# A change to a kernel

A Trainium2 kernel in raw Bass. Each change is traced through the code before it is run; then its result is given, and at the end why.

## The inputs

From the reference program:

~~~python
D_MODEL = 2048
BATCH = 1
SEQ = 256
DEPTH = 1
PLE_DIM = 256
MIX_WIDTH = D_MODEL
HG_KEY = 128
HG_VAL = 128
HG_WIDTH = MIX_WIDTH // 2
HG_HEADS = HG_WIDTH // HG_KEY
ATT_HEAD_DIM = 128
ATT_WIDTH = MIX_WIDTH - HG_WIDTH
ATT_HEADS = ATT_WIDTH // ATT_HEAD_DIM
DILATED_BRANCHES = ((128, 1), (512, 4), (2048, 16))
ATT_BLOCK = 128
CHUNK = 64
D_FF = 5632
CONV_WIDTH = 3
EPS = 1e-6
IN_SIZES = (HG_WIDTH, HG_WIDTH, HG_WIDTH, HG_WIDTH, ATT_WIDTH, ATT_WIDTH, ATT_WIDTH)
IN_COLS = sum(IN_SIZES)
MEM_LEN = 256
HEAD_DIM = 128
N_CONV_GROUPS = 4
CONV_W = N_CONV_GROUPS * HEAD_DIM
CONV_K = 31
N_FOX_HEADS = 8
FOX_W = N_FOX_HEADS * HEAD_DIM
N_MEM_HEADS = 4
MEM_W = N_MEM_HEADS * HEAD_DIM
MIX_W = CONV_W + FOX_W + MEM_W
Q_BLOCK = 128
FORGET_BIAS_INIT = 2.0
D_IN = 3 * CONV_W + 4 * FOX_W + N_FOX_HEADS + 2 * MEM_W
_drawn_inputs = setup_inputs
def setup_inputs(seed=0):
    out = dict(first_inputs(seed))
    for name, value in second_inputs(seed + 1).items():
        if name != "x":
            out[name + "_2"] = value
    return out
def setup_inputs(seed=0):
    import zlib
    import numpy as np
    out = dict(_drawn_inputs(seed))
    spreads = {}
    factors = {'conv_b': 3.489,
     'mem_2': 3.391,
     'norm_g_2': 4.972,
     'mem_norm_g_2': 8.0,
     'b_f_2': 64.0,
     'conv_b_2': 39.043,
     'conv_ln_g_2': 42.152,
     'conv_ln_b_2': 171.871,
     'w_mem_kv_2': 3.228}
    for name, (base, spread) in spreads.items():
        noise = np.random.default_rng([zlib.crc32(name.encode()), seed]).standard_normal(out[name].shape)
        drawn = base * np.exp(spread * noise) if base else spread * noise
        out[name] = __import__('jax').numpy.asarray(drawn.astype(out[name].dtype))
    for name, factor in factors.items():
        out[name] = (out[name] * factor).astype(out[name].dtype)
    return out
~~~

## The kernel

This version passes the check below. Parts that the changes do not touch are left out, as marked.

~~~python
from contextlib import ExitStack
import numpy as np
import concourse.bass as bass
from concourse import mybir
F32 = mybir.dt.float32
F32R = mybir.dt.float32r
BF16 = mybir.dt.bfloat16
U8 = mybir.dt.uint8
ALU = mybir.AluOpType
ACT = mybir.ActivationFunctionType
AX_X = mybir.AxisListType.X
P = 128
T = 256
# ... lines 14 to 51 left out
TILES_OUT = KT - 4
TOKEN_CELLS = (KT - TILES_OUT) * P
OUT_PARTS = 3
# ... lines 55 to 79 left out
def build(nc, a, out):
    with ExitStack() as ctx:
# ... lines 82 to 89 left out
        def over(name, region_at, offset, shape, dt=F32):
            return nc.alloc_sbuf_tensor_at(name, shape, dt, offset=region_at + offset)
# ... lines 92 to 113 left out
        cols = sb("cols", [P, 32])
        dummy = sb("dummy", [P, 8])
        x_col = dummy[:, 4:6]
# ... lines 117 to 119 left out
        mult = sb("mult", [P, 3 * P], BF16)
# ... lines 121 to 127 left out
        big_at = at[0]
        big = sb("big", [P, FT, 2 * T], F32R)
        KB = 1024
# ... lines 131 to 176 left out
        mixed = over("mixed", big_at, 64 * KB, [P, KT, T])
        sq1 = over("sq1", big_at, 80 * KB, [P, T])
        mem_again = over("mem_again", big_at, 48 * KB, [P, KT, T])
        first_up = over("first_up", big_at, 82 * KB, [P, 2, T])
        y = over("y", a_at, 0, [P, KT, T])
        p_raw = over("p_raw", a_at, 20 * KB, [P, 2, T])
        sq2 = over("sq2", a_at, 22 * KB, [P, T])
        y_sq = over("y_sq", a_at, 23 * KB, [P, T])
        xs_p = act_a[:, 8:10, :]
        xs_h = big[:, 0:KT, :]
        pe_out = over("pe_out", big_at, 32 * KB, [P, KT, T])
        pg_x = over("pg_x", big_at, 48 * KB, [P, 2, T])
        pg_s = over("pg_s", big_at, 50 * KB, [P, 2, T])
        ahead = over("ahead", big_at, 56 * KB, [P, BW])
        xs_y = big[:, 0:KT, :]
        xs_cv = big[:, 40:44, :]
        w2 = [32 * KB]
        def work2(name, shape):
            t = over(name, big_at, w2[0], shape)
            w2[0] += (int(np.prod(shape[1:])) * 4 + 31) // 32 * 32
            assert w2[0] <= 80 * KB
# ... lines 198 to 206 left out
        wfg_rows = over("wfg_rows", big_at, w2[0], [P, KT, P // 4])
# ... lines 208 to 223 left out
        fox_bias = work2("fox_bias", [P, 3 * P])
        c_wide = over("c_wide", big_at, 24 * KB, [P, HEADS, T])
        sq4 = work2("sq4", [P, 2, T])
        sq3 = sq4[:, 0, :]
        y_parts = (slice(0, 4), slice(4, 8), slice(8, 10), slice(10, 12), slice(12, 14), slice(14, 16))
        h4 = over("h4", a_at, 0, [P, TILES_OUT, T])
        token_sum = over("token_sum", a_at, 12 * KB, [P, TOKEN_CELLS])
        token_sq = over("token_sq", a_at, 14 * KB, [P, TOKEN_CELLS])
# ... lines 232 to 238 stand in the diff
        ps_sc = ctx.enter_context(nc.psum_tensor("ps_sc", [P, 2 * T], F32))
        ps_t = ctx.enter_context(nc.psum_tensor("ps_t", [P, 2 * T], F32))
        bank_a = ctx.enter_context(nc.psum_tensor("bank_a", [P, 2 * T], F32))
        ps_a, ps_cross = bank_a[:, 0:T], bank_a[:, T:T + P]
        bank_b = ctx.enter_context(nc.psum_tensor("bank_b", [P, 2 * T], F32))
        ps_b = bank_b[:, 0:T]
        wide_banks = [ps_lev[:, b, :, :].rearrange("p a b -> p (a b)") for b in range(2)]
        first_outputs = [ps_lev[:, 0, 0, :], ps_lev[:, 1, 0, :], ps_b]
        gate_banks = [wide_banks[1], ps_sc[:, :], ps_t[:, :], wide_banks[1]]
        out_banks = [ps[:, 0, :], ps[:, 1, :], wide_banks[0], ps[:, 1, :]]
        whole_outputs = [ps_lev[:, 0, 0, :], ps_lev[:, 1, 0, :], ps_sc[:, 0:T], ps_t[:, 0:T]]
        tail_banks = [ps[:, 0, :], ps[:, 1, :], ps_t[:, :]]
        pair_banks = [*wide_banks, ps_sc[:, :], ps_t[:, :], bank_b[:, :], ps[:, 0, :], ps[:, 1, :]]
        S = {}
        def s(name):
            if name not in S:
                S[name] = sem(name)
            return S[name]
        once = {name: (kind, n + 1) for kind, names in (
            ("summed", ("x_summed", "x_turned", "mixed_summed", "h1_summed", "mem_summed", "y_summed", "h3_summed", "fl_parts", "fl_ready", "rstd_turned", "uc_summed",
                        "usq_summed", "rest_turned", "tokens_0", "spread_0", "tokens_1", "part_turned_2", "part_turned_0", "part_turned_1")),
# ... lines 260 to 267 stand in the diff
            return s(kind), n
        steps = {name: (kind, n * count) for kind, count, names in (
            ("square_added", KT, ("mixed_acc", "y_acc", "h3_acc", "h4_acc")),
            ("gain_put", KT, ("mixed_gain", "y_gain", "h4_gain")),
            ("residual_made", QUARTERS, ("h1_made", "h2_made")),
            ("tile_high", KT, ("xs_mem_hi", "xs_u_hi")),
            ("quarter_squared", QUARTERS, ("x_squared", "h1_sq")),
        ) for n, name in enumerate(names)}
# ... lines 276 to 288 left out
        def x_part(c):
            return slice(KT + c * KT * T // QUARTERS if c else 0, KT + (c + 1) * KT * T // QUARTERS)
        def x_pair(n):
            return slice(KT + 2 * n * T if n else 0, KT + 2 * (n + 1) * T)
# ... lines 293 to 300 left out
        def split_of(k):
            return next(n for n, (k0, k1) in enumerate(SPLITS) if k0 <= k < k1)
        def landings(i, per, start, j):
            return i * (16 * per // NS) + 16 * ((start + j) // NS + 1)
        def by_tile(t, first, tile, m, inner=1):
            return bass.AP(t.tensor, t.offset + first, [t.ap[0], (tile, 2), (2 * m, P // (2 * m)), (inner, m)])
# ... lines 307 to 310 left out
        def tail_part(c):
            return slice(c * TILES_OUT * P // OUT_PARTS, (c + 1) * TILES_OUT * P // OUT_PARTS)
        def quarter(c):
            return slice(c * KT // QUARTERS, (c + 1) * KT // QUARTERS)
# ... lines 315 to 323 left out
        def _(sp):
            def load(g, source, slot):
                if not (isinstance(g, int) and g <= FIRST):
                    sp.wait_ge(w_used, g - (NS - 1))
                width = source.shape[-1]
                sp.dma_start(stage[:, slot, 0:width], source).then_inc(w_landed[slot], 16)
            def load_run(start, count, source):
                n = count // NS
                with sp.Fori(0, n) as i:
# ... lines 333 to 336 left out
            def constant(dst, name, done="consts_in"):
                full = tuple(slice(None) for _ in dst.shape)
                sp.dma_start(dst[full], a[name]).then_inc(s(done), 16)
            for n, (k0, k1) in enumerate(CHUNKS):
                sp.dma_start(three[:, k0:k1, :, :], a["w_three"][:, k0:k1, :, :]).then_inc(chunk_landed(n), 16)
            load(3, a["w_a"][3 - FIRST], 3)
            load(4, a["w_a"][4 - FIRST], 0)
            sp.dma_start(vec[:, :], a["vec"]).then_inc(s("consts_in"), 16)
# ... lines 345 to 353 left out
            sp.wait_ge(s("mix_done"), HEADS)
            for c in range(2 * QUARTERS):
                load(G_OUT + NS + c, a["w_a"][G_OUT + NS + c - FIRST], (G_OUT + NS + c) % NS)
                if c >= QUARTERS:
                    part = x_part(c - QUARTERS)
                    sp.dma_start(x_in[:, part], a["xT"][:, part]).then_inc(s("later_in"), 16)
            load_run(G_OUT + 3 * NS, G_UP - G_OUT - 3 * NS, a["w_a"][G_OUT + 3 * NS - FIRST:G_UP - FIRST])
            load_run(G_UP, NS, a["w_a"][G_UP - FIRST:G_UP + NS - FIRST])
            sp.dma_start(mem_again[:, :, :], a["memT"]).then_inc(s("later_in"), 16)
            load_run(G_UP + NS, G_DOWN - G_UP - NS, a["w_a"][G_UP + NS - FIRST:G_DOWN - FIRST])
            load_run(G_DOWN, 4, a["w_down"][0:4])
            sp.wait_ge(w_used, G_DOWN)
            sp.dma_start(p_raw[:, :, :], a["pT"]).then_inc(s("side_in"), 16)
# ... lines 367 to 369 left out
            sp.wait_ge(w_hi, G_PG + 1)
            sp.dma_start(ahead[:, :], a["w_b"][G_AHEAD - G_PE]).then_inc(w_landed[G_AHEAD % NS], 16)
            load_run(G_AHEAD + 1, G_CONV + 3 - G_AHEAD, a["w_b"][G_AHEAD + 1 - G_PE:])
            sp.wait_ge(s("h3_ready"), KT)
            sp.dma_start(bias_fox, a["bias_fox"]).then_inc(s("fox_in"), 16)
            sp.dma_start(wfg[:, :, :], a["wfg"]).then_inc(s("fox_in"), 16)
            load_run(G_CONV + 4, G_FOX + 1 - G_CONV, a["w_b"][G_CONV + 4 - G_PE:])
            sp.wait_ge(*event("c_ready"))
            sp.dma_start(a["c_rows"], cc[:, :]).then_inc(s("fox_in"), 16)
            load(G_FOX + 5, a["w_b"][G_FOX + 5 - G_PE], (G_FOX + 5) % NS)
            sp.wait_ge(s("fox_in"), 3 * 16)
            sp.dma_start(c_wide[:, :, :], a["c_rows"].rearrange("(o h) t -> o h t", o=1).to_broadcast([P, HEADS, T])).then_inc(s("fox_in"), 16)
            load_run(G_FOX + 6, G_OUT2 + NS - G_FOX - 6, a["w_b"][G_FOX + 6 - G_PE:G_OUT2 + NS - G_PE])
            sp.dma_start(token_gain[:, :], a["g_tail"].to_broadcast([P, TOKEN_CELLS])).then_inc(s("side_in"), 16)
            load_run(G_OUT2 + NS, N_BLOCKS - G_OUT2 - NS, a["w_b"][G_OUT2 + NS - G_PE:])
            features = slice(0, TILES_OUT * P)
            sp.wait_ge(*event("out_0"))
# ... lines 387 to 399 stand in the diff
        def _(act):
            chain = Chain(act, scalar_step)
            link = chain.link
            def ahead_hi():
                act.wait_ge(w_landed[G_AHEAD % NS], landings(0, NS, G_AHEAD, 0))
                act.wait_ge(w_used, G_AHEAD - NS + 1)
                act.activation(whi[:, G_AHEAD % NS, :], ahead[:, :], ACT.Copy).then_inc(w_hi, 1)
            def hi(start, i, per, j, cells=KT):
                slot = (start + j) % NS
                act.wait_ge(w_landed[slot], landings(i, per, start, j))
                act.activation(whi[:, slot, 0:cells * P], stage[:, slot, 0:cells * P], ACT.Copy).then_inc(w_hi, 1)
            def hi_in_halves(g):
                slot = g % NS
                act.wait_ge(w_landed[slot], landings(0, NS, g, 0))
                act.activation(whi[:, slot, 0:BW // 2], stage[:, slot, 0:BW // 2], ACT.Copy).then_inc(s("part_hi"), 1)
                act.activation(whi[:, slot, BW // 2:], stage[:, slot, BW // 2:], ACT.Copy).then_inc(w_hi, 1)
            def evac(u, b, ahead=0, bank=None, blocks=1):
                act.wait_ge(w_used, u + ahead + 1)
                act.wait_ge(out_free, u + 1)
                act.activation(small[:, b, :], (ps[:, b, :] if bank is None else bank)[:, T:2 * T], ACT.Copy).then_inc(small_ready, blocks)
            def inverse_root(t, waits, done, tables=True):
# ... lines 421 to 424 left out
                act.activation(t, t, ACT.Exp, scale=-0.5).then_inc(done, 1)
            def root_tables():
                act.preload_act_table_set("natural_log_exp_and_others")
            def norm(t, name, sums):
                act.wait_ge(*event(name + "_summed"))
                link(act.activation(t, sums, ACT.Ln, scale=1.0 / D, bias=eps[:, 0:1]))
                act.activation(t, t, ACT.Exp, scale=-0.5).then_inc(event(name + "_norm")[0], 1)
            def split_hi(dst, src, done, scale=1.0):
                act.activation(dst, src, ACT.Copy, scale=scale).then_inc(step(done, 0)[0] if done in steps else s(done), 1)
# ... lines 434 to 437 left out
            act.activation(dummy[:, 1:2], dummy[:, 0:1], ACT.Copy).then_inc(small_ready, FIRST)
# ... lines 439 to 442 left out
            def x_tile_hi(c):
                await_x(act, c)
                act.activation(act_a[:, c, 0:T], h[:, c, :], ACT.Copy, scale=x_gain[:, c:c + 1]).then_inc(s("xs_x_hi"), 1)
            act.wait_ge(s("xg"), WHOLE)
            act.activation(act_a[:, quarter(0), 0:T], xg[:, :, :], ACT.Copy).then_inc(s("xs_x_hi"), 1)
            squared(0)
            for k0, k1 in SPLITS:
# ... lines 450 to 453 left out
                act.activation(three_hi[:, k0:k1, :, :], three[:, k0:k1, :, :], ACT.Copy).then_inc(s("part_hi"), 1)
# ... lines 455 to 457 left out
            act.activation(whi[:, 3, BW // 2:], stage[:, 3, BW // 2:], ACT.Copy).then_inc(s("part_hi"), 1)
            act.activation(whi[:, 3, 0:BW // 2], stage[:, 3, 0:BW // 2], ACT.Copy).then_inc(w_hi, FIRST + 1)
# ... lines 460 to 466 left out
            def attention_turned(n):
                wait(act, "p_turned", n + 1)
                act.activation(pT[:, :], ps_t[:, 0:3 * P], ACT.Copy).then_inc(s("pT_ready"), 1)
            def attention_out(n):
                wait(act, "att_out", n + 1)
                for half, order in ((slice(0, P), slice(0, P)), (slice(P, T), slice(T - 1, P - 1, -1))):
                    act.activation(xs_mix[:, bass.ds(HEADS + n, 1), half], ps_b[:, order].unsqueeze(1), ACT.Copy).then_inc(s("att_hi"), 1)
            def recurrence_out(n):
                wait(act, "o_done", 2 * n + 2)
                act.activation(xs_mix[:, bass.ds(n, 1), 0:T], osb[:, :].unsqueeze(1), ACT.Copy).then_inc(s("o_hi"), 1)
            def tanh(e, x, lin, done, i, scale=1.0):
                wait(act, lin, i + 1)
                act.activation(e[:, :], x[:, :], ACT.Tanh, scale=scale).then_inc(s(done), 1)
            def turned(dst, ready):
                act.wait_ge(s(ready), 1)
                act.activation(dst, ps_t[:, 0:T].rearrange("p (a b) -> p a b", a=2), ACT.Copy).then_inc(s("values_kept"), 1)
            def values_kept(i, u):
# ... lines 484 to 486 left out
                for t in range(2):
                    act.activation(values[:, t, :, :], ps_t[:, t * T:(t + 1) * T].rearrange("p (a b) -> p a b", a=2), ACT.Copy,
                                   scale=x_col[:, t:t + 1]).then_inc(s("values_kept"), 1)
            def attention_exp(i):
                wait(act, "att_max", i + 1)
                act.activation(sm[:, 0:P], sm[:, 0:P], ACT.Exp, bias=cols[:, 2:3]).then_inc(s("att_exp"), 1)
                act.activation(sm[:, P:3 * P], sm[:, P:3 * P], ACT.Exp, bias=cols[:, 3:4]).then_inc(s("att_exp"), 1)
            def cross(i):
                wait(act, "lev_ready", i * 5 + 5)
                act.activation(sT[:, P:2 * P], ps_cross, ACT.Copy).then_inc(s("cross_ready"), 1)
# ... lines 497 to 500 left out
            def first_head():
# ... lines 502 to 512 left out
                act.activation(x_col[:, :], ps_t[:, T:2 * T:P], ACT.Copy).then_inc(event("x_col")[0], 1)
# ... lines 514 to 518 left out
            def second_head():
# ... lines 520 to 525 left out
                act.activation(ones_r[:, :], ones[:, :], ACT.Copy).then_inc(event("ones_rounded")[0], 1)
# ... lines 527 to 542 left out
                act.wait_ge(*event("x_col"))
# ... lines 544 to 601 left out
            for j in range(4):
                act.wait_ge(w_used, U_OUT + j + 1)
                act.wait_ge(out_free, U_OUT + j + 1)
                act.activation(small[:, j % 2, :], out_banks[j][:, T:2 * T], ACT.Copy).then_inc(small_ready, 1)
# ... lines 606 to 631 left out
            def split_gated(pair):
                act.wait_ge(s("gv_done"), pair + 1)
                act.activation(big[:, bass.ds(pair, 1), 0:T], cy[:, 1:2, :], ACT.Copy).then_inc(s("xs_g_hi"), 1)
            def mlp_pairs(i, first=False, last=False):
                for q in range(2):
                    u = U_UP + 4 * i + 2 * q
                    pair = 2 * i + q
                    if first and not q:
                        hi(G_UP, 0, 4, 3)
                        for n, bank in enumerate(wide_banks):
                            act.wait_ge(w_used, u + n + 1)
                            act.wait_ge(out_free, u + n + 1)
                            act.activation(small[:, n, :], bank[:, T:2 * T], ACT.Copy).then_inc(small_ready, 1)
# ... lines 645 to 674 left out
            def down_pair(i, first=False, last=False):
                for j in range(8):
# ... lines 677 to 681 left out
                    if j % 4 == 3:
                        act.wait_ge(w_used, G_DOWN + 8 * i + j + 1)
                        act.wait_ge(out_free, U_DOWN + 2 * i + j // 4 + 1)
                        act.activation(small[:, j // 4, :], ps[:, j // 4, T:2 * T], ACT.Copy).then_inc(small_ready, 1)
# ... lines 686 to 697 left out
            def keep(pairs):
                for p in pairs:
                    o = 2 * p + 1
                    output_made(act, G_PE + o // 8, o % 8, 7, o // 8 * 7)
                    act.activation(pe_out[:, 2 * p:2 * p + 2, :], pair_banks[p % len(pair_banks)].rearrange("p (a b) -> p a b", a=2),
                                   ACT.Copy).then_inc(s("pe_kept"), 1)
            def split_h2(n):
                act.wait_ge(*step("h2_made", n + 1))
                act.activation(xs_h[:, y_parts[n], 0:T], h[:, y_parts[n], :], ACT.Copy).then_inc(s("xs_h_hi"), 1)
# ... lines 707 to 718 left out
            def split_h3(k):
                act.wait_ge(s("h3_ready"), k + 1)
                act.activation(act_a[:, bass.ds(k, 1), 0:T], h[:, bass.ds(k, 1), :], ACT.Copy,
                               scale=column("norm_g_2", k)).then_inc(s("xs_n_hi"), 1)
# ... lines 723 to 741 left out
            for n in range(GROUPS):
# ... lines 743 to 750 left out
                if n == GROUPS - 1:
                    root_tables()
                    act.wait_ge(*event("z_abs"))
                    act.activation(z1[:, :], z1[:, :], ACT.Exp, scale=-1.0).then_inc(event("z_exp")[0], 1)
                    act.wait_ge(*event("z_exp"))
                    act.activation(z1[:, :], z1[:, :], ACT.Ln, bias=1.0).then_inc(event("z_ln")[0], 1)
                act.wait_ge(s("cv_lin"), n + 1)
                act.activation(ce[:, :], cx[:, 1, :], ACT.Tanh, scale=0.5).then_inc(s("cv_sig"), 1)
                if n == 0:
                    hi(G_CONV, 0, 0, 4)
            def fox_turned(n):
                wait(act, "fp_turned", n + 1)
                act.activation(fpT[:, 0:3 * P], ps_t[:, 0:3 * P], ACT.Copy).then_inc(s("fpT_ready"), 1)
            def fox_out(n):
                wait(act, "fo_done", n + 1)
                act.activation(xs_y[:, bass.ds(GROUPS + n, 1), 0:T], fo[:, :].unsqueeze(1), ACT.Copy).then_inc(s("fo_hi"), 1)
# ... lines 767 to 773 left out
            def tap_products(i, j):
# ... lines 775 to 777 left out
                for k in range(GROUPS):
                    act.activation(made[:, k:k + 1, :], upad[:, k:k + 1, bass.ds(4 * i + j, T)], ACT.Copy,
                                   scale=tap_column(4 * i + j, k)).then_inc(s("product_made"), 1)
# ... lines 781 to 794 left out
            def fox_values_kept(gr):
                act.wait_ge(w_used, fox_values_block(gr) + FOX_GROUP)
                wait(act, "fo_ready", gr * FOX_GROUP)
                act.wait_ge(*event("rcol_ready"))
                for t in range(2):
                    act.activation(fvfour[:, t, :], wide_banks[t], ACT.Copy, scale=cols[:, 28 + t:29 + t]).then_inc(s("fvtok_ready"), 1)
            def fox_head(i, before=None):
# ... lines 802 to 817 left out
                act.activation(fge[:, :], fgx[:, :], ACT.Tanh, scale=0.5).then_inc(s("fg_tanh"), 1)
                wait(act, "fox_max", i + 1)
                act.activation(fs[:, 0:P], fs[:, 0:P], ACT.Exp, bias=cols[:, 10:11], accum_out=cols[:, 12:13]).then_inc(s("fox_exp"), 1)
                act.activation(fs[:, P:3 * P], fs[:, P:3 * P], ACT.Exp, bias=cols[:, 11:12], accum_out=cols[:, 13:14]).then_inc(s("fox_exp"), 1)
# ... lines 822 to 826 left out
            def memory_turned(n):
                act.wait_ge(s("mp_turned"), n + 1)
                act.activation(fpT[:, :], ps_t[:, :], ACT.Copy).then_inc(s("mpT_ready"), 1)
            def memory_out(n):
                act.wait_ge(s("mo_done"), n + 1)
                act.activation(xs_y[:, GROUPS + HEADS + n, 0:T], fo[:, :], ACT.Copy).then_inc(s("mo_hi"), 1)
            for n in range(MEM_HEADS):
# ... lines 834 to 843 left out
                for t in range(2):
                    act.activation(fs[:, t * T:t * T + T], ps_sc[:, t * T:t * T + T], ACT.Exp, bias=cols[:, 20 + t:21 + t],
                                   accum_out=cols[:, 22 + t:23 + t]).then_inc(s("mem_exp"), 1)
                act.wait_ge(s("mg_lin"), n + 1)
                act.activation(fge[:, :], fgx[:, :], ACT.Tanh, scale=0.5).then_inc(s("mg_tanh"), 1)
                act.wait_ge(s("mv_turned"), n + 1)
                act.activation(fvtok[:, :, :], ps_b.rearrange("p (a b) -> p a b", a=2), ACT.Copy).then_inc(s("mvtok_ready"), 1)
            act.wait_ge(s("cl_ready"), GROUPS)
            act.activation(usq[:, :, :], uc[:, :, :], ACT.Tanh, scale=0.5).then_inc(event("cl_sig")[0], 1)
            for k in range(GROUPS):
# ... lines 854 to 857 left out
                if k == 0:
                    act.wait_ge(*event("cs_ready"))
                    act.activation(xs_cv[:, :, 0:T], uc[:, :, :], ACT.Copy).then_inc(s("xs_cv_hi"), 1)
# ... lines 861 to 863 left out
                act.activation(usq[:, k, :], sg_c[:, k, :], ACT.Tanh, scale=0.5).then_inc(s("cg_sig"), 1)
# ... lines 865 to 874 left out
            act.wait_ge(*event("rest_turned"))
            act.activation(token_rest[:, :], bank_b[:, :], ACT.Copy).then_inc(event("rest_kept")[0], 1)
            def token_root_made(half, src):
                one = slice(half, half + 1)
                squares = act.activation(token_sq[:, :], src, ACT.Square, accum_out=cols[:, 2 + half:3 + half])
                if half:
                    squares.then_inc(event("squared_1")[0], 1)
                    act.wait_ge(*event("squared_1"))
                else:
                    link(squares)
                act.wait_ge(*event("base_ready"))
# ... lines 886 to 901 stand in the diff
            link = chain.link
            def lo(start, i, per, j, cells=KT):
                dve.wait_ge(w_hi, i * per + (start + j + 1))
                slot = (start + j) % NS
                part = slice(0, cells * P)
                dve.tensor_tensor(wlo[:, slot, part], stage[:, slot, part], whi[:, slot, part].bitcast(F32),
                                  ALU.subtract).then_inc(w_lo, 1)
            def ahead_lo():
# ... lines 910 to 986 left out
            middle, half, ex = cols[:, 16:24], cols[:, 24:32], cols[:, 8:16]
# ... lines 988 to 1009 left out
            def attention_split(n):
                wait(dve, "att_hi", 2 * n + 2)
                for half, order, low in ((slice(0, P), slice(0, P), slice(T, T + P)),
                                         (slice(P, T), slice(T - 1, P - 1, -1), slice(T + P, 2 * T))):
                    dve.tensor_tensor(xs_mix[:, bass.ds(HEADS + n, 1), low], ps_b[:, order].unsqueeze(1),
                                      xs_mix[:, bass.ds(HEADS + n, 1), half].bitcast(F32), ALU.subtract).then_inc(s("att_split"), 1)
# ... lines 1016 to 1050 left out
            def attention_max(i):
# ... lines 1052 to 1056 left out
                dve.tensor_scalar(cols[:, 2:4], cols[:, 0:2], -1.0, None, ALU.mult).then_inc(s("att_max"), 1)
            def attention_weights(i):
# ... lines 1059 to 1063 left out
                dve.tensor_scalar(sm[:, 0:P], sm[:, 0:P], cols[:, 6:7], None, ALU.mult).then_inc(s("p_ready"), 1)
                dve.tensor_scalar(sm[:, P:3 * P], sm[:, P:3 * P], cols[:, 7:8], None, ALU.mult).then_inc(s("p_ready"), 1)
# ... lines 1066 to 1356 left out
            def logits_added():
                dve.wait_ge(*event("fl_parts"))
                dve.tensor_copy(fs[:, 0:T], ps_t[:, 0:T]).then_inc(event("fl_added")[0], 1)
            def logits_bent():
# ... lines 1361 to 1364 left out
                dve.tensor_tensor(z1[:, :], zf[:, :], z1[:, :], ALU.max).then_inc(event("z_abs")[0], 1)
                link(dve.tensor_scalar(zf[:, :], zf[:, :], 0.0, None, ALU.min))
            for n in range(GROUPS):
# ... lines 1368 to 1384 left out
                if n == 1:
# ... lines 1386 to 1388 left out
                    dve.tensor_tensor(wfg_rows[:, :, 0:HEADS], wfg[:, :, :],
                                      column("norm_g_2", 0, KT).unsqueeze(2).to_broadcast([P, KT, HEADS]),
                                      ALU.mult).then_inc(event("wfg_ready")[0], 1)
# ... lines 1392 to 1397 left out
            def forget_gate():
                dve.wait_ge(*event("z_ln"))
                link(dve.tensor_tensor(z2[:, :], z1[:, :], zf[:, :], ALU.subtract))
                dve.tensor_tensor_scan(cc[:, :], one8[:, :], z2[:, :], 0.0, ALU.mult, ALU.add).then_inc(event("c_ready")[0], 1)
# ... lines 1402 to 1409 left out
            def fox_values(gr, before=None):
                for j in range(FOX_GROUP):
                    lo(fox_values_block(gr) + j + 3, 0, 0, 0)
                    if gr == 0 and j == 0:
                        dve.wait_ge(*event("rstd_turned"))
                        dve.tensor_copy(cols[:, 28:30], bank_b[:, 0:T:P]).then_inc(event("rcol_ready")[0], 1)
# ... lines 1416 to 1419 left out
            def fox_head(i, before=None):
# ... lines 1421 to 1439 left out
                dve.tensor_scalar(cols[:, 10:12], cols[:, 8:10], -1.0, None, ALU.mult).then_inc(s("fox_max"), 1)
# ... lines 1441 to 1443 left out
                dve.tensor_scalar(fs[:, 0:P], fs[:, 0:P], cols[:, 14:15], None, ALU.mult).then_inc(s("fp_ready"), 1)
                dve.tensor_scalar(fs[:, P:3 * P], fs[:, P:3 * P], cols[:, 15:16], None, ALU.mult).then_inc(s("fp_ready"), 1)
# ... lines 1446 to 1464 left out
            for n in range(MEM_HEADS):
                u = U_MEM + 2 * n
                if n == 3:
                    dve.wait_ge(*event("usq_summed"))
# ... lines 1469 to 1476 left out
                dve.tensor_scalar(cols[:, 20:22], cols[:, 18:20], -1.0, None, ALU.mult).then_inc(s("mem_max"), 1)
# ... lines 1478 to 1486 left out
                if n == 1:
# ... lines 1488 to 1490 left out
                    dve.tensor_tensor(usq[:, :, :], uc[:, :, :], uc[:, :, :], ALU.mult).then_inc(event("usq_ready")[0], 1)
# ... lines 1492 to 1496 left out
            dve.wait_ge(*event("cl_sig"))
            dve.scalar_tensor_tensor(out=uc[:, :, :], in0=usq[:, :, :], scalar=1.0, in1=uc[:, :, :],
                                     op0=ALU.add, op1=ALU.mult).then_inc(event("cs_ready")[0], 1)
# ... lines 1500 to 1524 left out
            def out2(i, j, ahead):
# ... lines 1526 to 1531 left out
                dve.tensor_tensor(h4[:, bass.ds(k, 1), :], tmp[:, j % 2:j % 2 + 1, :], h[:, bass.ds(k, 1), :],
# ... lines 1533 to 1537 left out
            dve.wait_ge(*event("rest_turned"))
            dve.tensor_scalar(cols[:, 0:2], ps_a[:, 0:2], 1.0 / D, EPS, ALU.mult, ALU.add).then_inc(event("base_ready")[0], 1)
            def first_tokens_scaled():
                dve.wait_ge(*event("spread_0"))
                n = TILES_OUT // OUT_PARTS
                by = ps_sc[:, 0:P].unsqueeze(1).to_broadcast([P, n, P])
                for c in range(OUT_PARTS):
                    made = o_out[:, 0, tail_part(c)].rearrange("p (k t) -> p k t", t=P)
# ... lines 1546 to 1564 stand in the diff
            chain = Chain(pool, pool_step)
            link = chain.link
            def decays(i):
                wait(pool, "fk_ready", i + 1)
                wait(pool, "q_ready", i + 1)
                wait(pool, "lev_ready", i * 5)
                for L in range(LEVELS):
                    m = 2 ** L
# ... lines 1573 to 1609 left out
            def token_norm(i, first=False):
                for q in range(4):
# ... lines 1612 to 1614 left out
                    src = first_up[:, q, :] if first and q < 2 else tmp[:, q % 2, :]
                    pool.tensor_tensor(upb[:, q % 2, 2:T + 2], src, rstd[:, :], ALU.mult).then_inc(s("up_ready"), 1)
# ... lines 1617 to 1644 left out
            def add_tap(i, j):
                made = (sg_c, usq)[j % 2]
                for half in range(2):
                    pair = slice(2 * half, 2 * half + 2)
                    pool.wait_ge(s("product_made"), i * 16 + 4 * j + 2 * half + 2)
                    if not (isinstance(i, int) and j == 1):
                        pool.wait_ge(s("product_added"), i * 8 + 2 * (j - 1) + half - 1)
# ... lines 1652 to 1669 left out
            pool.wait_ge(*event("usq_ready"))
# ... lines 1671 to 1673 left out
            squares_and_gain(TILES_OUT, lambda i: h4[:, bass.ds(i, 1), :], sq4[:, 0:1, :],
                             lambda i: pool.wait_ge(s("h4_ready"), i + 1), "h4", "final_g")
        @block.tensor
        def _(pe):
# ... lines 1678 to 1699 left out
            def turn(dst, src, done, inc=1):
                ins = pe.transpose(dst, src, ident[:, :])
                if inc:
                    ins.then_inc(s(done), 1)
# ... lines 1704 to 1771 left out
            def token_values(start, i, n):
# ... lines 1773 to 1776 left out
                for c in range(KT // 2):
                    k, cell = n * KT // 2 + c, slice(c * T, (c + 1) * T)
                    for t in range(2):
                        half = ps_t[:, t * T:(t + 1) * T]
# ... lines 1781 to 1799 left out
            def attention_value_turned():
                pe.wait_ge(s("av_ready"), 1)
                pe.wait_ge(s("values_kept"), 1)
                pe.wait_ge(*event("x_col"))
# ... lines 1804 to 1851 left out
            def second_head():
# ... lines 1853 to 1869 left out
                pe.wait_ge(*event("ones_rounded"))
# ... lines 1871 to 1906 left out
            first, half = 5, 11
# ... lines 1908 to 1973 left out
            def parts(g, outs, last, per, xs, pairs_from=None):
                pe.wait_ge(w_lo, g + 1)
                for o in outs:
                    if pairs_from is None:
                        place = whole_outputs[o]
                    else:
# ... lines 1980 to 1984 left out
                        place = pair_place(pairs_from + o)
# ... lines 1986 to 2024 left out
            for j in range(2, 2 * GROUPS):
                whole(G_CONV, 0, 0, j, U_CONV + j, j % 2, act_a)
                if j == 2 * GROUPS - 3:
                    pe.wait_ge(*event("wfg_ready"))
# ... lines 2029 to 2032 left out
                if j == 2 * GROUPS - 2:
                    pe.wait_ge(*event("fl_added"))
# ... lines 2035 to 2094 left out
            for n in range(MEM_HEADS):
# ... lines 2096 to 2110 left out
                turn(ps_b[:, 0:P], mkv[:, MEM_HEADS + n, 0:P], None, 0)
                turn(ps_b[:, P:T], mkv[:, MEM_HEADS + n, P:T], "mv_turned")
                if n == 0:
                    column_sums(ps_lev[:, 0, 0, :], [sg_c[:, 2, :]], lambda n: event("uc_sum"), "uc_summed")
                if n == 2:
                    column_sums(ps_lev[:, 1, 0, :], [usq[:, 0, :]], lambda n: event("usq_sum"), "usq_summed")
# ... lines 2117 to 2131 left out
            def tokens(j, half, last=False, part=range(KT // 4)):
                slot = (G_OUT2 + TILES_OUT + j) % NS
                pe.wait_ge(w_lo, G_OUT2 + TILES_OUT + j + 1)
                for c in part:
                    k = j * (KT // 4) + c
                    cell = slice(c * TOKEN_CELLS, (c + 1) * TOKEN_CELLS)
                    x_hi, x_lo = xs_y[:, k, half * P:(half + 1) * P], xs_y[:, k, T + half * P:T + (half + 1) * P]
                    pe.matmul(wide_banks[half], x_hi, whi[:, slot, cell], start=k == 0, stop=False)
                    pe.matmul(wide_banks[half], x_hi, wlo[:, slot, cell], start=False, stop=False)
                    ins = pe.matmul(wide_banks[half], x_lo, whi[:, slot, cell], start=False, stop=k == KT - 1)
                if last:
                    ins.then_inc(event(f"tokens_{half}")[0], 1)
            def root_spread():
                pe.wait_ge(*event("root_0"))
                pe.matmul(ps_sc[:, 0:P], cols[:, 6:7].to_broadcast([P, P]), ident[:, :], start=True, stop=True).then_inc(event("spread_0")[0], 1)
# ... lines 2147 to 2149 left out
            pe.wait_ge(*step("h4_acc", TILES_OUT))
            for half in range(2):
                pe.matmul(ps_a[:, half:half + 1], acc[:, half * P:(half + 1) * P], ones[:, 0:1], start=True, stop=True)
            for n in range(KT - TILES_OUT):
                pe.matmul(wide_banks[1][:, n * P:(n + 1) * P], h[:, TILES_OUT + n, P:T], ident[:, :], start=False, stop=False)
            for n in range(KT - TILES_OUT - 1):
                turn(bank_b[:, n * P:(n + 1) * P], h[:, TILES_OUT + n, 0:P], None, 0)
            turn(bank_b[:, 3 * P:], h[:, KT - 1, 0:P], "summed")
            tokens(2, 0)
            tokens(3, 0, last=True)
            tokens(1, 1)
            tokens(2, 1, part=range(2))
            root_spread()
            tokens(2, 1, part=range(2, 4))
            tokens(3, 1, last=True)
            pe.wait_ge(*step("h4_gain", TILES_OUT))
            n = TILES_OUT // OUT_PARTS
            for c in (2, 0, 1):
                for k in range(n - 1):
                    turn(tail_banks[c][:, k * P:(k + 1) * P], h4[:, c * n + k, P:T], None, 0)
                turn(tail_banks[c][:, (n - 1) * P:], h4[:, c * n + n - 1, P:T], "summed")
def kernel(**inputs):
    import concourse.bacc as bacc
    from concourse.bass_utils import run_bass_kernel_spmd
    f32, b16 = np.float32, mybir.dt.np(BF16)
    get = {n: np.asarray(x) for n, x in inputs.items()}
    def features(x):
        return np.ascontiguousarray(x.T.reshape(-1, P, x.shape[0]).transpose(1, 0, 2))
    def vector(x):
        return x.reshape(-1, P).T
    def blocks(w):
        k, n = w.shape
# ... lines 2182 to 2207 left out
    last = get["w_out_2"][0][:, TILES_OUT * P:].reshape(4, KT // 4, P, TOKEN_CELLS).transpose(0, 2, 1, 3).reshape(4, P, BW)
    w_b = np.concatenate([w_pe, blocks(get["w_pg"][0]), conv, fox, mem, blocks(cv_g), pw, blocks(get["w_out_2"][0][:, :TILES_OUT * P]), last])
# ... lines 2210 to 2252 left out
    first = np.concatenate([tiles, got[0, :, TILES_OUT * P:]], axis=1)
    return np.ascontiguousarray(np.concatenate([first, got[1]], axis=0)).reshape(1, T, D)
~~~

## The check

Each version is built for the chip and then run in the instruction-level simulator with its race detector on. The run must end, and the outputs must be finite and agree with the reference within bounds. A version can fail by a data race, a semaphore race, a deadlock, NaN or inf, wrong values, a read of memory that it has not written, or a refusal by the build. The simulator fills memory that was never written with NaN and refuses most reads of bytes that still belong to an earlier tile.

## Change 1, to the kernel above

~~~diff
--- before.py
+++ after.py
@@ -232,7 +232,7 @@
         o_out = over("o_out", a_at, 16 * KB, [P, 2, D])
         token_gain = over("token_gain", big_at, 80 * KB, [P, TOKEN_CELLS])
         token_rest = over("token_rest", big_at, 82 * KB, [P, TOKEN_CELLS])
-        token_gained = over("token_gained", big_at, 84 * KB, [P, 2, TOKEN_CELLS])
+        token_gained = over("token_gained", big_at, 84 * KB, [P, TOKEN_CELLS])
         assert at[0] <= nc.sbuf_top, at[0] - nc.sbuf_top
         ps = ctx.enter_context(nc.psum_tensor("ps", [P, 2, 2 * T], F32))
         ps_lev = ctx.enter_context(nc.psum_tensor("ps_lev", [P, 2, 2, T], F32))
@@ -260,8 +260,8 @@
             ("mean_square", ("uc_ms",)),
             ("normed", ("x_norm", "mixed_norm", "h1_norm", "mem_norm", "y_norm", "h3_norm", "uc_norm")),
             ("squares_added", ("mem_sum", "uc_sum", "usq_sum")),
-            ("vector_made", ("x_halved", "h1_halved", "wfg_ready", "fl_added", "z_abs", "c_ready", "rcol_ready", "usq_ready", "cs_ready", "base_ready", "token_summed", "gained_0", "gained_1")),
-            ("scalar_made", ("x_col", "ones_rounded", "z_exp", "z_ln", "cl_sig", "rest_kept", "root_0", "out_0", "squared_1", "root_1", "part_out_2", "out_1")),
+            ("vector_made", ("x_halved", "h1_halved", "wfg_ready", "fl_added", "z_abs", "c_ready", "rcol_ready", "usq_ready", "cs_ready", "base_ready", "token_summed", "gained_0")),
+            ("scalar_made", ("x_col", "ones_rounded", "z_exp", "z_ln", "cl_sig", "rest_kept", "root_0", "out_0", "squared_1", "root_1", "part_out_2", "part_out_0", "part_out_1")),
         ) for n, name in enumerate(names)}
         def event(name):
             kind, n = once[name]
@@ -387,13 +387,13 @@
             sp.dma_start(out[0][:, TILES_OUT * P:], o_out[:, 0, TILES_OUT * P:]).then_inc(s("out_done"), 16)
             sp.wait_ge(s("o_ready"), OUT_PARTS)
             sp.dma_start(out[0][:, features], o_out[:, 0, features]).then_inc(s("out_done"), 16)
-            sp.wait_ge(*event("part_out_2"))
-            sp.dma_start(out[1][:, tail_part(2)], o_out[:, 1, tail_part(2)]).then_inc(s("out_done"), 16)
-            sp.wait_ge(s("o_ready"), OUT_PARTS + 1)
-            sp.dma_start(out[1][:, tail_part(0)], o_out[:, 1, tail_part(0)]).then_inc(s("out_done"), 16)
-            sp.wait_ge(*event("out_1"))
+            for n, c in enumerate((2, 0)):
+                sp.wait_ge(s("o_ready"), OUT_PARTS + n + 1)
+                sp.wait_ge(*event(f"part_out_{c}"))
+                sp.dma_start(out[1][:, tail_part(c)], o_out[:, 1, tail_part(c)]).then_inc(s("out_done"), 16)
+            sp.wait_ge(s("o_ready"), OUT_PARTS + 3)
             sp.dma_start(out[1][:, TILES_OUT * P:], o_out[:, 1, TILES_OUT * P:]).then_inc(s("out_done"), 16)
-            sp.wait_ge(s("o_ready"), OUT_PARTS + 2)
+            sp.wait_ge(*event("part_out_1"))
             sp.dma_start(out[1][:, tail_part(1)], o_out[:, 1, tail_part(1)]).then_inc(s("out_done"), 16)
             sp.wait_ge(s("out_done"), (3 + OUT_PARTS) * 16)
         @block.scalar
@@ -886,16 +886,20 @@
                 link(act.activation(cols[:, 4 + half:5 + half], cols[:, 2 + half:3 + half], ACT.Ln, scale=1.0 / D, bias=cols[:, one]))
                 act.activation(cols[:, 6 + half:7 + half], cols[:, 4 + half:5 + half], ACT.Exp, scale=-0.5).then_inc(event(f"root_{half}")[0], 1)
                 act.wait_ge(*event(f"root_{half}"))
-                if half:
-                    act.wait_ge(*event("part_turned_2"))
-                    act.activation(o_out[:, 1, tail_part(2)], tail_banks[2], ACT.Copy, scale=cols[:, 7:8]).then_inc(event("part_out_2")[0], 1)
-                act.wait_ge(*event(f"gained_{half}"))
-                act.activation(o_out[:, half, TILES_OUT * P:], token_gained[:, half, :], ACT.Copy,
-                               scale=cols[:, 6 + half:7 + half]).then_inc(event(f"out_{half}")[0], 1)
+            def last_part_made(c, columns):
+                act.wait_ge(*event(f"part_turned_{c}"))
+                first = tail_part(c).start
+                act.activation(o_out[:, 1, first + columns.start:first + columns.stop], tail_banks[c][:, columns], ACT.Copy,
+                               scale=cols[:, 7:8]).then_inc(event(f"part_out_{c}")[0], 1)
             act.wait_ge(*event("token_summed"))
             token_root_made(0, token_sum[:, :])
+            act.wait_ge(*event("gained_0"))
+            act.activation(o_out[:, 0, TILES_OUT * P:], token_gained[:, :], ACT.Copy, scale=cols[:, 6:7]).then_inc(event("out_0")[0], 1)
             act.wait_ge(*event("tokens_1"))
             token_root_made(1, wide_banks[1])
+            last_part_made(2, slice(T, 2 * T))
+            last_part_made(0, slice(T, 2 * T))
+            last_part_made(1, slice(0, 2 * T))
         @block.vector
         def _(dve):
             chain = Chain(dve, vector_step)
@@ -1546,19 +1550,21 @@
                     dve.tensor_tensor(made, h4[:, c * n:(c + 1) * n, 0:P], by, ALU.mult).then_inc(s("o_ready"), 1)
             def last_tokens_scaled():
                 dve.wait_ge(*event("root_1"))
-                for c in range(OUT_PARTS - 1):
+                for c in (2, 0):
                     dve.wait_ge(*event(f"part_turned_{c}"))
-                    dve.tensor_scalar(o_out[:, 1, tail_part(c)], tail_banks[c], cols[:, 7:8], None, ALU.mult).then_inc(s("o_ready"), 1)
+                    first = tail_part(c).start
+                    dve.tensor_scalar(o_out[:, 1, first:first + T], tail_banks[c][:, 0:T], cols[:, 7:8], None,
+                                      ALU.mult).then_inc(s("o_ready"), 1)
+                dve.scalar_tensor_tensor(out=o_out[:, 1, TILES_OUT * P:], in0=wide_banks[1], scalar=cols[:, 7:8], in1=token_gain[:, :],
+                                         op0=ALU.mult, op1=ALU.mult).then_inc(s("o_ready"), 1)
             dve.wait_ge(s("side_in"), 2 * 16)
             dve.wait_ge(*event("rest_kept"))
             dve.wait_ge(*event("tokens_0"))
             dve.tensor_tensor(token_sum[:, :], wide_banks[0], token_rest[:, :], ALU.add).then_inc(event("token_summed")[0], 1)
             dve.wait_ge(*event("token_summed"))
-            dve.tensor_tensor(token_gained[:, 0, :], token_sum[:, :], token_gain[:, :], ALU.mult).then_inc(event("gained_0")[0], 1)
+            dve.tensor_tensor(token_gained[:, :], token_sum[:, :], token_gain[:, :], ALU.mult).then_inc(event("gained_0")[0], 1)
             dve.wait_ge(*step("h4_gain", TILES_OUT))
             first_tokens_scaled()
-            dve.wait_ge(*event("squared_1"))
-            dve.tensor_tensor(token_gained[:, 1, :], wide_banks[1], token_gain[:, :], ALU.mult).then_inc(event("gained_1")[0], 1)
             last_tokens_scaled()
         @block.gpsimd
         def _(pool):
~~~

### Trace

1. The diff, hunk by hunk.
 - `token_gained` shrinks from [P, 2, TOKEN_CELLS] to [P, TOKEN_CELLS] at `big_at + 84 KB`.
 - `once`: `gained_1` leaves `vector_made`; `out_1` leaves `scalar_made`, and `part_out_0`, `part_out_1` join it.
 - SP: token-half-1 stores now wait on `o_ready` 4, 5, 6 and on the three `part_out` events.
 - ACT: the part 2 copy and the gained copy leave `token_root_made`; `last_part_made` copies columns T:2T of banks 2 and 0 and all of bank 1.
 - DVE: `last_tokens_scaled` takes columns 0:T of banks 2 and 0, then a `scalar_tensor_tensor` on `wide_banks[1]`. The `squared_1` wait and second gained product are removed.

2. Shapes. `TOKEN_CELLS` is 4 * 128 = 512, KT is 16 and `TILES_OUT` is 12. `tail_part(c)` is 512 columns: 0:512, 512:1024, 1024:1536. For c = 2, `first` is 1024: DVE writes 1024:1280 and ACT writes 1280:1536. For c = 0, DVE writes 0:256 and ACT 256:512. For c = 1, ACT writes 512:1024. The last feature run 1536:2048 comes from DVE. All 2048 columns of `o_out[:, 1]` are covered once, with no overlapping writers.

3. Can the numbering of `scalar_made` slip? The order is `x_col` 1, `ones_rounded` 2, `z_exp` 3, `z_ln` 4, `cl_sig` 5, `rest_kept` 6, `root_0` 7, `out_0` 8, `squared_1` 9, `root_1` 10, `part_out_2` 11, `part_out_0` 12, `part_out_1` 13. The tail of ACT issues rest copy, root 0, out 0, the square of half 1, root 1, then parts 2, 0, 1. The two sequences agree, all incremented from one strict FIFO engine.

4. `vector_made`: `base_ready` is 10, `token_summed` 11, `gained_0` 12. DVE issues exactly these in order. `gained_1` has no remaining wait, since the ACT line `act.wait_ge(*event(f"gained_{half}"))` is gone and only `gained_0` is awaited. No wait is left unreachable here.

5. `summed` on the PE side: after `tokens_1`, the loop `for c in (2, 0, 1)` increments for parts 2, 0, 1, and the name list ends `part_turned_2`, `part_turned_0`, `part_turned_1`. ACT and DVE consume in an order compatible with it. PE waits on nothing produced by the changed tail except `root_0`, so no cycle appears.

6. `o_ready`: `first_tokens_scaled` makes 3. Part 2 makes 4, part 0 makes 5, the last-token product makes 6. SP trips: n = 0, c = 2 waits for 4 and `part_out_2`; n = 1, c = 0 waits for 5 and `part_out_0`. It then waits for 6 before storing 1536:2048, and for `part_out_1` before storing 512:1024. Stores: two for half 0, then four, six in all, and the final wait is (3 + 3) * 16 = 96. The counts meet.

7. Does the new DVE product satisfy the engine? `in0=wide_banks[1]` is PSUM fp32, `in1=token_gain` is SBUF and `scalar=cols[:, 7:8]` is a [P, 1] operand. The Trainium skill's PSUM page allows at most one PSUM tensor input, which holds here. All operands start at partition 0. `token_gain` was landed before `dve.wait_ge(s("side_in"), 2 * 16)` passed, a wait still ahead of it on DVE.

8. Was the removed `squared_1` wait needed? It kept DVE away from `wide_banks[1]` while ACT squared that bank. The new read of `wide_banks[1]` comes after `dve.wait_ge(*event("root_1"))`, count 10, which follows `squared_1`, 9, on ACT. ACT never reads that bank again. That bank is therefore ordered, and PE's last write to it completed at `tokens_1`.

9. Is anything equally ordered on `tail_banks[2]`, which is all of `ps_t`? ACT runs `act.wait_ge(*event(f"root_{half}"))`, then `act.wait_ge(*event("part_turned_2"))`, then reads `ps_t` columns 256:512. DVE runs `dve.wait_ge(*event("root_1"))`, the same `part_turned_2` wait, then reads `ps_t` columns 0:256. Neither waits for the other: ACT's increment `part_out_2` is awaited only by SP, and DVE's `o_ready` only by SP. The columns 0:512 fp32 are one 2 KiB bank, and both reads cover all four quadrants.

10. Do two reads at disjoint columns matter? The Trainium skill's PSUM page says any two different engines on one bank and quadrant at once raise a collision, ACT reading with DVE reading included, disjoint columns too, and readers can get wrong data. The rest of this kernel respects that: `evac` waits `out_free, u + 1` before reading the T:2T half of a bank, and `attention_split` waits `att_hi` before reading `ps_b`. The old tail gave each bank to one engine.

11. Can timing keep them apart? Both engines are released by the same later event of `root_1` and `part_turned_2`, unless DVE is still inside `first_tokens_scaled`. The reads are 256 elements long on each side, hundreds of nanoseconds. Even if one is delayed, nothing orders them.

12. `tail_banks[0]`, `ps[:, 0, :]`: after its part 2 copy ACT waits only `part_turned_0` and reads 256:512; DVE does the same for 0:256. It is a second unordered pair in one bank. DVE could also lag so that its bank 2 read meets ACT's bank 0 read, but that does not create an order. `tail_banks[1]` is read by ACT alone.

13. Weighing: counts, coverage, operands and the shrunken buffer all hold, and no value error follows from the arithmetic. The fault met first is the unordered pair of ACT and DVE reads of `ps_t`, repeated on `ps[:, 0, :]`. The expected result is a reported PSUM bank conflict; the remaining doubt is whether the detector counts a read against a read.

Verdict before the run: it fails with a data race (chance of passing: 13 in 100).

### Result

The version failed with a data race.

~~~text
PsumBankConflict: PSUM bank conflict (core 0): DVE READ(ps_t) and the earlier Activation READ(ps_t) both use PSUM bank 5, partitions 0-31, and nothing orders them: the earlier instruction is Activation instruction #1214 and engine DVE is only synchronized with Activation instructions through #1213.
Prior Instruction I-2555 : ACT Activation wait:S[summed]>=17 out=[dt.float32@o_out_150_set+3328:[[4096, 128], [1, 256]]] in=[dt.float32@ps_t_set+256:[[512, 128], [1, 256]], 0, dt.float32@cols_65_set+7:[[32, 128], [1, 1]], 0] func=ActivationFunctionType.Copy  update:S[scalar_made]++1
Current Instruction I-4889 : DVE TensorScalarPtr wait:S[summed]>=17 out=[dt.float32@o_out_150_set+3072:[[4096, 128], [1, 256]]] in=[dt.float32@ps_t_set:[[512, 128], [1, 256]], dt.float32@cols_65_set+7:[[32, 128], [1, 1]]] op0=AluOpType.mult reverse0=False op1=AluOpType.bypass reverse1=False apply_transpose=False is_tensor_scalar_addr=False is_scalar_tensor_tensor=False is_tensor_tensor_scan=False negate_second_output=False  update:S[o_ready]++1
~~~

## Trying a fix

Steps 9 and 12 found this fault. Bank 5 is `ps_t`; the Activation read at +256, #1214, is `part_out_2`, while DVE knows Activation only through #1213, `root_1`. DVE needs each `part_out` event before its half, on `ps[:, 0, :]` too.

~~~diff
--- before.py
+++ after.py
@@ -1553,4 +1553,5 @@
                 for c in (2, 0):
                     dve.wait_ge(*event(f"part_turned_{c}"))
+                    dve.wait_ge(*event(f"part_out_{c}"))
                     first = tail_part(c).start
                     dve.tensor_scalar(o_out[:, 1, first:first + T], tail_banks[c][:, 0:T], cols[:, 7:8], None,
~~~

DVE now reads `ps_t` after count 11 of `scalar_made` and `ps[:, 0, :]` after count 12, so each read follows the ACT copy of that bank. ACT waits for nothing that DVE makes after `root_1`, so no cycle arises, and `o_ready` keeps its counts 4, 5 and 6. `wide_banks[1]` is ordered through `root_1`. The remaining risk is a second fault in the new `scalar_tensor_tensor` or the stores. Chance of passing: 91 in 100.

The patched version passed the check.

The run confirms that DVE's waits for `part_out_2` and `part_out_0` satisfy the detector on both shared banks, though the patched version was not run on a chip. The patch cures the fault and keeps the split. It gives up the overlap of the two halves of one bank. The run did not test the wait on `ps[:, 0, :]` alone, and the `part_turned` waits beside the new ones are now redundant.

## Why change 1 failed

The rule is in the Trainium skill's PSUM page: a ScalarE read and a VectorE read in one bank and quadrant at once raise `PSUM_COLLISION` on trn2 and mostly return wrong data. Before the change, in the tail's copies of the parts of token half 1, ACT alone read out `ps_t`, and DVE alone the two banks of `ps`. On a chip the collision can occur whenever the reads overlap; this kernel was not run on a chip.

The trace in hindsight. The forecast before the run was right. Steps 9 and 10 decided it. The recounted numbers hold, `root_1` 10, `o_ready` 6 and 96 for the stores included.

Step 10 overstates with "The old tail gave each bank to one engine". That holds for the three `tail_banks`, but `wide_banks[1]` was squared by ACT and multiplied by DVE, ordered by `squared_1`, as step 8 notes.

The result settles step 13's doubt, since the detector reports two reads. The second pair, on `ps[:, 0, :]` in step 12, is real in the code but was not reached by the message. The patched version orders it as well, through `part_out_0`.

To carry over. When a change splits the evacuation of one PSUM bank between ScalarE and VectorE and both read the same 32-partition quadrant, look for a wait between the two engines' reads. A shared wait on the producer and disjoint columns do not order them.
